# A change to a kernel

A Trainium2 kernel in raw Bass. Each change is traced through the code before it is run; then its result is given, and at the end why.

## The inputs

From the reference program:

~~~python
D_MODEL = 1024
BATCH = 1
SEQ = 1024
DEPTH = 1
HEAD_DIM = 64
N_ATT_HEADS = 6
N_KV_GROUPS = 2
ATT_WIDTH = N_ATT_HEADS * HEAD_DIM
KV_WIDTH = N_KV_GROUPS * HEAD_DIM
N_IDX_HEADS = 8
IDX_DIM = 32
TOPK_MAX = 256
Q_BLOCK = 128
CONV_CHANNELS = 384
SHORT_CONV_K = 3
N_CROSS_HEADS = 4
CROSS_WIDTH = N_CROSS_HEADS * HEAD_DIM
MEM_LEN = 256
N_BRANCHES = 3
D_FF = 2816
FFN_CONV_K = 3
ROPE_THETA = 500000.0
ROPE_FRACTION = 4
NORM_EPS = 1e-6
PROJ_SIZES = (ATT_WIDTH, KV_WIDTH, KV_WIDTH, N_IDX_HEADS * IDX_DIM, IDX_DIM, N_IDX_HEADS,
              3 * CONV_CHANNELS, CROSS_WIDTH, N_BRANCHES * D_MODEL)
PROJ_WIDTH = sum(PROJ_SIZES)
N_MIXERS = 2
N_MEM = 256
MEM_HEADS = 4
MEM_HD = 64
SB_HEADS = 12
SB_HD = 64
SB_BLOCK = 128
HG_HEADS = 6
HG_DK = 128
HG_DV = 128
HG_CHUNK = 64
D_FF_2 = 4 * D_MODEL
D_MIX = SB_HEADS * SB_HD + MEM_HEADS * MEM_HD
SB_PROJ = 3 * SB_HEADS * SB_HD + MEM_HEADS * MEM_HD
N_LAYERS_A = (DEPTH + N_MIXERS - 1) // N_MIXERS
LN_EPS = 1e-5
def setup_inputs(seed=0):
    out = dict(first_inputs(seed))
    for name, value in second_inputs(seed + 1).items():
        if name != "x":
            out[name + "_2"] = value
    return out
def setup_inputs(seed=0):
    import zlib
    import numpy as np
    out = dict(_drawn_inputs(seed))
    spreads = {}
    factors = {'b_gate': 8.0, 'g_mem': 8.0, 'g_ffn': 4.074, 'g_final': 2.702, 'ln_ffn_b_2': 2.782}
    for name, (base, spread) in spreads.items():
        noise = np.random.default_rng([zlib.crc32(name.encode()), seed]).standard_normal(out[name].shape)
        drawn = base * np.exp(spread * noise) if base else spread * noise
        out[name] = __import__('jax').numpy.asarray(drawn.astype(out[name].dtype))
    for name, factor in factors.items():
        out[name] = (out[name] * factor).astype(out[name].dtype)
    return out
~~~

## The kernel

This version passes the check below. Parts that the changes do not touch are left out, as marked.

~~~python
from contextlib import ExitStack
import numpy as np
import concourse.bass as bass
from concourse import mybir
F32 = mybir.dt.float32
F32R = mybir.dt.float32r
ACT = mybir.ActivationFunctionType
ALU = mybir.AluOpType
AX = mybir.AxisListType
P = 128
S = 1024
D = 1024
KB = D // P
TB = S // P
MEM = 256
HD = 64
ATT_H, GROUPS = 6, 2
IDX_H, IDX_D = 8, 32
TOPK = 256
# ... lines 20 to 26 left out
SCALE = HD ** -0.5
IDX_SCALE = (IDX_H * IDX_D) ** -0.5
NEG = -1e30
TAKEN = -3e38
# ... lines 31 to 42 left out
T_FF = T_WO + KB
FULL, REST = FB // FG, FB % FG
# ... lines 45 to 54 left out
FF_USES = 2 * FG + KB
U_KV2 = T_FF + FULL * FF_USES
# ... lines 57 to 63 left out
for _name, _n in (("g_mix", KB), ("g_mem", KB), ("g_ffn", KB), ("g_final", KB), ("ln1_g", KB),
                  ("ln1_b", KB), ("ln2_g", KB), ("ln2_b", KB), ("b_gate", 3 * KB), ("taps_short", 9),
                  ("pick_wi", IDX_H), ("taps_ff", 6 * FB)):
    SMALL[_name] = _at
# ... lines 68 to 75 stand in the diff
HEAD_STEPS = 12
PAIR_STEPS = 2 * HEAD_STEPS
STICK_STEPS = SB_H * HEAD_STEPS
TURN_LAG, PV_LAG = 6, 8
# ... lines 80 to 87 left out
    for _n in range(24):
# ... lines 89 to 98 left out
def score_at(i):
    return P * (i * (i + 1) // 2)
# ... lines 101 to 104 left out
def build(nc, io, out):
    with ExitStack() as ctx:
        base = (nc.sbuf_base + 31) // 32 * 32
        def at(name, shape, dtype, kib):
            return nc.alloc_sbuf_tensor_at(name, shape, dtype, offset=base + int(kib * 1024))
        def sem(name):
            return ctx.enter_context(nc.semaphore(name))
        def pair(name):
            return [sem(f"{name}{s}") for s in range(2)]
# ... lines 114 to 118 left out
        T = at("T", [P, 4, S], F32, 88)
        mats = {name: at(name, [P, P], F32, 104 + 0.5 * n) for n, name in enumerate(MATRICES)}
        ident, ones = mats["ident"], mats["ones"]
# ... lines 122 to 125 left out
        Y0 = 112
        k_f = at("k_f", [P, S], F32, Y0)
        q_f = at("q_f", [P, 3, S], F32, Y0 + 4)
        v_f = at("v_f", [P, TB, P], F32, Y0 + 16)
        score = at("score", [P, score_at(TB)], F32, Y0 + 20)
# ... lines 131 to 145 left out
        qi_hi, qi_lo = (at(n, [P, 2, IDX_S], F32R, 88 + 6 * m) for m, n in enumerate(("qi_hi", "qi_lo")))
        ki_hi, ki_lo = (at(n, [P, S], F32R, Y0 + 98 + 4 * m) for m, n in enumerate(("ki_hi", "ki_lo")))
        stack_in = at("stack_in", [P, 4 * STACK], F32, Y0 + 36)
        stack_mats = at("stack_mats", [P, 4, STACK], F32R, Y0 + 106)
        ki_stack = at("ki_stack", [P, S], F32R, Y0 + 46)
        qi_stack = at("qi_stack", [P, IDX_H, IDX_S], F32R, Y0 + 50)
        yc_hi = at("yc_hi", [P, 3, S], F32R, Y0 + 74)
# ... lines 153 to 161 stand in the diff
        qc2_f = at("qc2_f", [P, 2, S], F32, Y0 + 38)
        y2_f = at("y2_f", [P, KB, S], F32, Y0 + 38)
        qs_hi, qs_lo, ks = (at(n, [P, 3, S], F32R, Y0 + 12 * m) for m, n in enumerate(("qs_hi", "qs_lo", "ks")))
# ... lines 165 to 169 left out
        out_low = at("out_low", [HD, 2, 512], F32, Y0 + 104)
        stay = [at(f"stay{n}", [P, 512], F32, kib) for n, kib in enumerate((96, 98, 100, 102, 107, Y0 + 36, Y0 + 108))]
# ... lines 172 to 175 left out
        row_max, neg_max = tiny[:, 0:8], tiny[:, 8:16]
        row_sum, inv_sum = tiny[:, 16:24], tiny[:, 24:32]
# ... lines 178 to 181 left out
        dense = ctx.enter_context(nc.psum_tensor("dense", [P, 2, S], F32))
        side = ctx.enter_context(nc.psum_tensor("side", [P, 2, S], F32))
        weights_loaded = [sem(f"weights_loaded{r}") for r in range(RAW)]
        weights_rounded, weights_split = sem("weights_rounded"), sem("weights_split")
        tile_done, first_done = sem("tile_done"), sem("first_of_two_done")
        sums_free = pair("sums_free")
        consts_in, tables_in, x_back, out_stored = sem("consts_in"), sem("tables_in"), sem("x_back"), sem("out_stored")
        x_loaded = [sem(f"x_loaded{c}") for c in range(4)]
        mem_loaded, mem2_loaded = sem("mem_loaded"), sem("mem2_loaded")
        met = {e: sem(f"met_{e}") for e in ("pe", "act", "dve")}
        squares, added, summed = sem("squares_ready"), sem("squares_added"), sem("residuals_summed")
        sum_ready, own_ready = sem("sum_ready"), sem("own_sums_ready")
        std_ready, diag_ready, spread_ready = sem("std_ready"), sem("diagonals_ready"), sem("spread_ready")
        scaled, shifted = sem("scaled_ready"), sem("shifted_ready")
        centred, mean_ready = sem("centred_ready"), sem("mean_ready")
        parts = {n: (sem(n + "_rounded"), sem(n + "_split")) for n in (
            "h", "mem", "ym", "yc", "ya", "merged", "h2", "hidden", "x2", "mem2", "y2", "x3", "hidden2")}
        yc_ready = sem("conv_out_ready")
        turned, roped, turn_free = sem("proj_turned"), sem("proj_rotated"), pair("turn_free")
        idx_round, idx_split, stacked, stack_copied = (sem("index_rounded"), sem("index_split"), sem("index_stacked"),
                                                       sem("index_stack_copied"))
        idx_ready, rel_ready, rel_used = sem("index_products"), sem("relu_ready"), sem("relu_used")
# ... lines 204 to 209 stand in the diff
        att_sums, att_free, merged_sum = sem("att_out_ready"), pair("att_out_free"), sem("merged_ready")
        tap_ready, taps_done, acted = sem("first_tap_ready"), sem("taps_done"), sem("hidden_gate_ready")
        product_ready, squared = sem("hidden_product_ready"), sem("hidden_squared")
        v_copied, v_turned, v_rounded, v_split = (sem("stick_values_copied"), sem("stick_values_turned"),
                                                  sem("stick_values_rounded"), sem("stick_values_split"))
        half_done = sem("stick_half_done")
        q_rounded, q_split, k_rounded, k_split = (sem("stick_q_rounded"), sem("stick_q_split"), sem("stick_k_rounded"),
                                                  sem("stick_k_split"))
        z_ready, stay_ready, scanned, w_ready = (sem("z_ready"), sem("stay_ready"), sem("stay_scanned"),
                                                 sem("stick_weights_ready"))
        w_turned, w_round, w_split = sem("stick_weights_turned"), sem("stick_weights_rounded"), sem("stick_weights_split")
        pv_done, low_ready, y_copied = sem("stick_pv_done"), sem("stick_low_parts_ready"), sem("stick_heads_copied")
        x_spilled, x_returned = sem("x_spilled"), [sem(f"x_returned{n}") for n in range(2)]
        spill_gate = nc.dram_tensor("spill_gate", [KB, P, S], F32).ap()
# ... lines 224 to 229 stand in the diff
            return side[:, 0, 512 * (m % 2) + c0:512 * (m % 2) + 512]
        def z_bank(n):
            return side[:, 1, 512 * (n % 2):512 * (n % 2) + chunk(n)[5]]
        def project_bank(p, c, half):
            return dense[:, 1 if p == 0 and c == 1 else 0, 512 * half:512 * half + 512]
# ... lines 235 to 242 left out
        def meet(eng, me, count):
            count[0] += 1
            eng.drain().then_inc(met[me], 1)
            for other in met:
                if other != me:
                    eng.wait_ge(met[other], count[0])
# ... lines 249 to 273 left out
        def _(pool):
            def split(t, r, loads):
                pool.wait_ge(weights_loaded[r], loads)
                pool.tensor_tensor(w_hi[:, r % 2, :], raw[:, r, :], zero[:, 0:1].broadcast_to([P, D]), ALU.add).then_inc(weights_rounded, 1)
# ... lines 278 to 281 left out
            pool.drain()
# ... lines 283 to 298 left out
            def split_part(t, part):
# ... lines 300 to 311 left out
                done = pool.tensor_tensor(w_lo[:, t % 2, half], raw[:, t % RAW, half], w_hi[:, t % 2, half].bitcast(F32),
                                          ALU.subtract)
                if part == 3:
                    done.then_inc(weights_split, 1)
            def stick_steps():
                for n in range(STICK_STEPS):
                    w, width = weights_of(n), chunk(n)[5]
                    pool.wait_ge(scanned, n + 1)
                    pool.tensor_tensor(w[:, 0:width - 1], w[:, 0:width - 1], stay[n % STRIPS][:, 1:width], ALU.mult
                                       ).then_inc(w_ready, 1)
                    if n in SPLIT_W:
# ... lines 323 to 328 stand in the diff
                pool.tensor_tensor(ya_lo[:, :, cols], ya_f[:, :, cols], ya_hi[:, :, cols].bitcast(F32), ALU.subtract
                                   ).then_inc(parts["ya"][1], 1)
            split_tiles(T_ATT + 2, T_KV2)
            for t in range(T_KV2, T_KV2 + 4):
                pool.wait_ge(weights_rounded, t + 1)
                pool.tensor_tensor(w_lo[:, t % 2, :], raw[:, t % RAW, :], w_hi[:, t % 2, :].bitcast(F32), ALU.subtract
# ... lines 335 to 339 left out
        def _(pe):
            met_n, norm_n = [0], {"sq": 0, "added": 0, "summed": 0, "diag": 0}
# ... lines 342 to 358 left out
            def tile(t, u, hi=a_hi, lo=a_lo, blocks=KB, width=S, at_block=0, ready=None, i=0, per=(0, 0),
# ... lines 360 to 364 left out
                product(t % 2, halves(dense, s, width), hi, lo, blocks, at_block, ready).then_inc(done, 1)
# ... lines 366 to 428 left out
            for t in range(T_KI, T_MEM):
# ... lines 430 to 435 left out
                if t == 2:
# ... lines 437 to 444 left out
                    for b in range(TB):
                        last = pe.matmul(side[:, 0, b * IDX_H:b * IDX_H + IDX_H], T[:, 0, b * P:b * P + P],
                                         small[:, SMALL["pick_wi"]:SMALL["pick_wi"] + IDX_H], start=True, stop=True,
                                         skip_group_check=True)
# ... lines 449 to 492 left out
            def probs_turn(n, n0, blocks):
                pe.wait_ge(lg_p, n0 + n + 1)
                if n >= 2:
                    pe.wait_ge(lg_oc, n0 + n - 1)
                for b in range(blocks):
                    last = pe.transpose(dense[:, n % 2, b * P:b * P + P], T[:, n % 2, b * P:b * P + P], ident[:, :])
                last.then_inc(lg_t, 1)
            def memory(u_kv, qc, n0):
                emptied(pe, u_kv + 2)
                emptied(pe, u_kv + 3)
                for mt in range(2):
                    for j in range(2):
                        last = pe.transpose(side[:, 0, mt * MEM + j * P:mt * MEM + j * P + P],
                                            vm_t[:, j, mt * P:mt * P + P], ident[:, :])
                last.then_inc(mturned, 1)
                meet(pe, "pe", met_n)
                for n in range(TB + 2):
                    if n < TB:
                        if n >= 2:
                            pe.wait_ge(lg_exp, n0 + n - 1)
                        for h in range(4):
                            o = 512 * (h % 2) + MEM * (h // 2)
                            r = slice(HD * (h % 2), HD * (h % 2) + HD)
                            last = pe.matmul(side[:, n % 2, o:o + MEM], qc[r, h // 2, n * P:n * P + P], km_f[r, h // 2, :],
                                             start=h < 2, stop=True, skip_group_check=True)
                        last.then_inc(lg_ready, 1)
                    if 1 <= n <= TB:
                        probs_turn(n - 1, n0, KB)
                    if n >= 2:
                        b = n - 2
                        pe.wait_ge(lg_tc, n0 + b + 1)
                        for h in range(4):
                            q = 2 * (h % 2) + h // 2
                            for mt in range(2):
                                last = pe.matmul(dense[:, b % 2, h * P:h * P + P], vm_f[:, mt, h // 2 * P:h // 2 * P + P],
                                                 T[:, 2 + b % 2, (2 * q + mt) * P:(2 * q + mt) * P + P],
                                                 start=h == 0 and mt == 0, stop=mt == 1, skip_group_check=True)
                        last.then_inc(lg_o, 1)
                meet(pe, "pe", met_n)
# ... lines 532 to 534 left out
            def gate_blocks(i):
                for j in range(2):
                    for c in range(4):
# ... lines 538 to 540 left out
                        else:
                            if isinstance(i, int) and j == 0:
                                pe.wait_ge(parts["yc"][1], 3)
                                pe.wait_ge(parts["ym"][1], 2)
                            tile(t, t, hi=yc_hi, lo=yc_lo, blocks=3, i=i, per=(8, 8), done=first_done)
                            if not isinstance(i, int):
                                pe.wait_ge(branch_free[j], i)
# ... lines 548 to 574 stand in the diff
                t = T_ATT + n
                tile(t, t, hi=ya_hi, lo=ya_lo, blocks=3, done=first_done)
                if n >= 2:
                    pe.wait_ge(att_free[n % 2], n // 2)
                product(t % 2, halves(side, n % 2), ya_hi, ya_lo, 3, at_block=3).then_inc(tile_done, 1)
            for n in range(KB):
                if n == 0:
                    two_tiles(T_WO, T_WO, parts["merged"][1], lag=4)
# ... lines 583 to 610 left out
            h2 = parts["h2"][1]
            hidden = parts["hidden"][1]
            repeat(pe, FULL, feed(T_FF, T_FF, 2 * FG, hidden, FG, (FF_TILES, FF_USES), h2, 0))
            for n in range(4):
                tile(T_KV2 + n, U_KV2 + n, hi=m_hi, lo=m_lo, width=MEM, ready=parts["mem2"][1] if n == 0 else None)
            feed(T_REST, U_REST, 2 * REST, hidden, REST, (0, 0), None, FULL * FG)(0)
            rms()
# ... lines 618 to 624 stand in the diff
                    if half == 0:
                        pe.wait_ge(weights_split, t + 1)
                    if c == 0 and p:
                        pe.wait_ge(v_split, 2 * p - 1 + half)
# ... lines 629 to 632 left out
                o, x = project_bank(p, c, half), slice(512 * half, 512 * half + 512)
# ... lines 634 to 646 left out
            def scores(n):
# ... lines 648 to 660 left out
                pe.matmul(z, qs_lo[:, s, q], ks[:, s, k], start=False, stop=True, skip_group_check=True).then_inc(z_ready, 1)
# ... lines 662 to 670 left out
            def values(u):
                head, kind, b = u // HEAD_STEPS, u % HEAD_STEPS // 4, 3 - u % 4
                c0, kb = P * b if kind < 2 else 0, b + 4 * (kind == 1)
                first = u % 4 == 0 and kind < 2
# ... lines 675 to 681 left out
                pe.matmul(o, sv[:, head % 3, kb, :], wt_lo[:, u % 2, c0:512], start=False, stop=group_end(u) is not None,
                          skip_group_check=True).then_inc(pv_done, 1)
# ... lines 684 to 713 left out
        def _(act):
            met_n, norm_n = [0], {"added": 0, "own": 0, "scaled": 0}
# ... lines 716 to 762 left out
            for t in range(2):
                act.activation(qi_hi[:, t, :], qi_f[:, t, TOPK:S], ACT.Copy).then_inc(idx_round, 1)
            for n in range(IDX_H + 1):
                act.wait_ge(stacked, n + 1)
                act.activation(ki_stack[0:STACK, :] if n == 0 else qi_stack[0:STACK, n - 1, :],
                               side[0:STACK, n % 2, 0:S if n == 0 else IDX_S], ACT.Copy).then_inc(stack_copied, 1)
            for n in range(IDX_STEPS):
# ... lines 770 to 773 left out
                act.activation(T[:, n % 2, 0:P * (i + 1)], side[:, n % 2, 0:P * (i + 1)], ACT.Relu).then_inc(rel_ready, 1)
# ... lines 775 to 777 left out
            def memory(yf, y0, n0):
                meet(act, "act", met_n)
                for n in range(TB + 2):
                    if n < TB:
                        act.wait_ge(lg_max, n0 + n + 1)
                        if n >= 2:
                            act.wait_ge(lg_t, n0 + n - 1)
                        for q in range(4):
                            e = 4 * (n % 2) + q
                            last = act.activation(T[:, n % 2, q * MEM:q * MEM + MEM], side[:, n % 2, q * MEM:q * MEM + MEM],
                                                  ACT.Exp, bias=neg_max[:, e:e + 1], scale=SCALE,
                                                  accum_out=row_sum[:, e:e + 1])
                        last.then_inc(lg_exp, 1)
                    if 1 <= n <= TB:
                        copy_turned(n - 1, n0, S)
                    if n >= 2:
                        b = n - 2
                        act.wait_ge(lg_o, n0 + b + 1)
                        heads = dense[:, b % 2, 0:512].rearrange("p (j e q) -> p j e q", j=2, e=2)
                        for e in range(2):
                            r = slice(HD * e, HD * e + HD)
                            last = act.activation(yf[r, y0:y0 + 2, b * P:b * P + P], heads[r, :, e, :], ACT.Copy)
                        last.then_inc(lg_oc, 1)
            def copy_turned(n, n0, width):
                act.wait_ge(lg_t, n0 + n + 1)
                if n >= 2:
                    act.wait_ge(lg_o, n0 + n - 1)
                act.activation(T[:, 2 + n % 2, 0:width], dense[:, n % 2, 0:width], ACT.Copy).then_inc(lg_tc, 1)
            memory(ym_f, 0, 0)
            act.drain()
# ... lines 808 to 813 stand in the diff
                if j:
                    act.wait_ge(conv_used, j)
                act.activation(T[:, 0, :], dense[:, t % 2, :], ACT.Copy).then_inc(sums_free[t % 2], 1)
                act.wait_ge(yc_ready, j + 1)
                act.activation(yc_hi[:, j, :], T[:, 2, :], ACT.Copy).then_inc(parts["yc"][0], 1)
            def gate_blocks(i):
                first = isinstance(i, int)
                for j in range(2):
                    t = T_GATE + 4 * j
                    for c in range(3):
                        b = SMALL["b_gate"] + 3 * j + c
                        act.activation(bias_now[:, :], small[:, b:b + 1] if first else small[:, bass.ds(i * 6 + b, 1)], ACT.Copy)
                        act.drain()
# ... lines 827 to 834 left out
                        act.drain()
                        if c == 0:
                            act.dma_start(spill_gate[bass.ds(i * 2 + j, 1)].rearrange("a p s -> p (a s)")
                                          if not first else spill_gate[j], T[:, j, :]).then_inc(gate_spilled[j], 16)
                    act.wait_ge(part_ready, i * 2 + (j + 1))
                    act.dma_start(spill_part[bass.ds(i * 2 + j, 1)].rearrange("a p s -> p (a s)")
                                  if not first else spill_part[j], gates[:, 2 * j, :]).then_inc(part_spilled[j], 16)
# ... lines 842 to 845 left out
            meet(act, "act", met_n)
            def fetch(j):
                act.dma_start(back[:, 2 * (j % 2), :], spill_gate[j]).then_inc(fetched[j % 2], 16)
# ... lines 849 to 873 stand in the diff
                    fetch(j + 2)
                act.activation(a_hi[:, j, :], T[:, j % 2, :], ACT.Copy).then_inc(parts["merged"][0], 1)
                if j in (KB // 2 - 2, KB - 2):
                    half = slice(0, KB // 2) if j < KB // 2 else slice(KB // 2, KB)
# ... lines 878 to 882 left out
            act.activation(m_hi[:, :, :], m_in[:, :, :], ACT.Copy).then_inc(parts["mem2"][0], 1)
            def gated(i, t0, n_f, f0, per):
                cols = SMALL["taps_ff"] + 6 * f0
                act.drain()
                act.activation(taps_act[:, 0:6 * n_f], small[:, bass.ds(i * (6 * FG) + cols, 6 * n_f)]
                               if not isinstance(i, int) else small[:, cols:cols + 6 * n_f], ACT.Copy)
                act.drain()
                for f in range(n_f):
                    for c in range(2):
# ... lines 892 to 895 left out
                        if f >= 2 or not isinstance(i, int) or f0:
                            act.wait_ge(parts["hidden"][1] if c == 0 else product_ready, i * FG + (f0 + f - 1))
                        act.activation(T[:, slot, :], dense[:, u % 2, :], ACT.Copy,
                                       scale=taps_act[:, 6 * f + 3 * c + 2:6 * f + 3 * c + 3]).then_inc(tap_ready, 1)
# ... lines 900 to 902 left out
                    act.activation(b_hi[:, f, :], T[:, 2 * (f % 2), :], ACT.Copy).then_inc(parts["hidden"][0], 1)
            gu = [T_FF]
            repeat(act, FULL, lambda i: gated(i, T_FF, FG, 0, FF_TILES))
            for n in range(5):
                if n < 4:
# ... lines 908 to 911 left out
                    act.activation(w_hi[:, t % 2, :], raw[:, t % RAW, :], ACT.Copy).then_inc(weights_rounded, 1)
                if n:
                    memory_copy(T_KV2 + n - 1, U_KV2 + n - 1, n - 1, None)
# ... lines 915 to 917 left out
            root(TB, EPS_RMS)
            round_scaled(a_hi, lambda k: x_res[:, k, :], "x2")
            for n in range(2):
# ... lines 921 to 927 stand in the diff
                src, x = project_bank(p, 0, half), slice(512 * half, 512 * half + 512)
                if half:
                    act.wait_ge(tile_done, T_SB + 3 * p + 1)
                else:
                    act.wait_ge(half_done, 3 * p + 1)
                for e in range(2):
                    if 2 * p + e >= 3:
                        act.wait_ge(z_ready, HEAD_STEPS * (2 * p + e - 2))
                    for d in range(2):
                        last = act.activation(qs_hi[HD * d:HD * d + HD, (2 * p + e) % 3, x], src[HD * e:HD * e + HD, :], ACT.Copy,
                                              scale=SCALE)
# ... lines 939 to 949 left out
            def copy_values(p, half):
# ... lines 951 to 954 left out
                act.activation(sv_t[:, 512 * half:512 * half + 512], project_bank(p, 2, half), ACT.Copy).then_inc(v_copied, 1)
# ... lines 956 to 1016 left out
        def _(dve):
            met_n, norm_n = [0], {"sum": 0, "std": 0, "shift": 0, "sq": 0, "added": 0, "summed": 0, "centred": 0}
# ... lines 1019 to 1125 left out
            for n in range(IDX_STEPS):
                i, h = TOPK // P + n // IDX_H, n % IDX_H
                w = P * (i + 1)
                sc = score[:, score_at(i):score_at(i) + w]
                dve.wait_ge(rel_ready, n + 1)
                if h == 0:
                    dve.tensor_scalar(sc, T[:, n % 2, 0:w], wi_f[:, i, h:h + 1], None, ALU.mult).then_inc(rel_used, 1)
                else:
                    dve.drain()
                    dve.scalar_tensor_tensor(sc, T[:, n % 2, 0:w], wi_f[:, i, h:h + 1], sc, ALU.mult, ALU.add
                                             ).then_inc(rel_used, 1)
            dve.drain()
# ... lines 1138 to 1140 left out
            dve.drain()
            def topk_round():
                for i in range(TOPK // P, TB):
                    dve.max(best[:, i - TOPK // P, :], score[:, score_at(i):score_at(i + 1)])
                dve.drain()
                for i in range(TOPK // P, TB):
                    sc = score[:, score_at(i):score_at(i + 1)]
                    dve.match_replace(sc, best[:, i - TOPK // P, :], sc, TAKEN)
                dve.drain()
            def memory(n0, layer):
                dve.wait_ge(mturned, layer + 1)
                dve.tensor_copy(vm_f[:, :, :], side[:, 0, 0:512].rearrange("p (m d) -> p m d", m=2))
                meet(dve, "dve", met_n)
                for n in range(TB):
                    e = 4 * (n % 2)
                    dve.wait_ge(lg_ready, n0 + n + 1)
                    dve.tensor_reduce(row_max[:, e:e + 4], side[:, n % 2, :].rearrange("p (q m) -> p q m", q=4), AX.X,
                                      ALU.max)
                    dve.drain()
                    dve.tensor_scalar(neg_max[:, e:e + 4], row_max[:, e:e + 4], -SCALE, None, ALU.mult
                                      ).then_inc(lg_max, 1)
                    dve.wait_ge(lg_exp, n0 + n + 1)
                    dve.reciprocal(inv_sum[:, e:e + 4], row_sum[:, e:e + 4])
                    dve.drain()
                    for q in range(4):
                        pq = T[:, n % 2, q * MEM:q * MEM + MEM]
                        last = dve.tensor_scalar(pq, pq, inv_sum[:, e + q:e + q + 1], None, ALU.mult)
                    last.then_inc(lg_p, 1)
            memory(0, 0)
# ... lines 1170 to 1175 stand in the diff
                    topk_round()
                emptied(dve, t)
                dve.wait_ge(tile_done, t + 2)
                dve.tensor_tensor(T[:, 1, :], dense[:, (t + 1) % 2, :], T[:, 0, :], ALU.mult
                                  ).then_inc(sums_free[(t + 1) % 2], 1)
                dve.drain().then_inc(conv_used, 1)
                dve.tensor_scalar(T[:, 2, :], T[:, 1, :], par("taps_short", 3 * j + 2), None, ALU.mult)
                for d in (1, 2):
                    dve.drain()
                    dve.scalar_tensor_tensor(T[:, 2, d:S], T[:, 1, 0:S - d], par("taps_short", 3 * j + 2 - d), T[:, 2, d:S],
                                             ALU.mult, ALU.add)
                dve.drain()
# ... lines 1188 to 1190 left out
                dve.drain().then_inc(yc_ready, 1)
                low((yc_hi[:, j, :], yc_lo[:, j, :]), j, T[:, 2, :], "yc", j + 1)
            def gate_blocks(i):
                for j in range(2):
# ... lines 1195 to 1201 left out
                    dve.tensor_tensor(g1, dense[:, (t + 3) % 2, :], g1, ALU.mult).then_inc(sums_free[(t + 3) % 2], 1)
                    dve.wait_ge(tile_done, i * 8 + (t + 4))
                    dve.tensor_tensor(g2, side[:, j, :], g2, ALU.mult).then_inc(branch_free[j], 1)
# ... lines 1205 to 1229 stand in the diff
                    t, m = T_ATT + j // 2, j // 2
                    src = dense[:, t % 2, :] if j % 2 == 0 else side[:, m % 2, :]
                    if j >= 2:
                        dve.wait_ge(parts["merged"][1], j - 1)
# ... lines 1234 to 1240 left out
                    dve.drain()
# ... lines 1242 to 1258 left out
            dve.wait_ge(parts["mem2"][0], 1)
            for k in range(KB):
                dve.tensor_tensor(m_lo[:, k, :], m_in[:, k, :], m_hi[:, k, :].bitcast(F32), ALU.subtract
                                  ).then_inc(parts["mem2"][1], 1)
# ... lines 1263 to 1277 left out
            def gated(i, t0, u0, n_f, f0, per, n0, behind=None):
                cols = SMALL["taps_ff"] + 6 * f0
                dve.drain()
                dve.tensor_copy(taps_dve[:, 0:6 * n_f], small[:, bass.ds(i * (6 * FG) + cols, 6 * n_f)]
                                if not isinstance(i, int) else small[:, cols:cols + 6 * n_f])
                dve.drain()
                for f in range(n_f):
                    for c in range(2):
                        u, slot = u0 + 2 * f + c, 2 * (f % 2) + c
                        dve.wait_ge(tap_ready, i * (2 * FG) + (2 * (f0 + f) + c + 1))
                        for d in (1, 2):
# ... lines 1289 to 1291 left out
                            if d == 1:
                                dve.drain()
                        last.then_inc(sums_free[u % 2], 1)
                        dve.drain().then_inc(taps_done, 1)
                    g, v = T[:, 2 * (f % 2), :], T[:, 2 * (f % 2) + 1, :]
                    dve.wait_ge(acted, i * FG + (f0 + f + 1))
                    dve.tensor_tensor(g, g, v, ALU.mult).then_inc(product_ready, 1)
                    dve.wait_ge(parts["hidden"][0], i * FG + (f0 + f + 1))
                    dve.tensor_tensor(b_lo[:, f, :], g, b_hi[:, f, :].bitcast(F32), ALU.subtract
                                      ).then_inc(parts["hidden"][1], 1)
                down(i, t0 + 2 * n_f, u0 + 2 * n_f, per, n0, behind)
            repeat(dve, FULL, lambda i: gated(i, T_FF, T_FF, FG, 0, FF_TILES, 12))
            gated(0, T_REST, U_REST, REST, FULL * FG, 0, 12 + FULL * KB // 2, behind=lambda n: add_square(n - 1))
# ... lines 1305 to 1311 stand in the diff
            dve.drain()
            def take_q(p, half):
                src, x = project_bank(p, 0, half), slice(512 * half, 512 * half + 512)
                dve.wait_ge(q_rounded, 2 * p + half + 1)
                for e in range(2):
                    r, s = slice(HD * e, HD * e + HD), (2 * p + e) % 3
                    for d in range(2):
                        last = dve.scalar_tensor_tensor(qs_lo[HD * d:HD * d + HD, s, x], src[r, :], SCALE,
                                                        qs_hi[r, s, x].bitcast(F32), ALU.mult, ALU.subtract)
# ... lines 1321 to 1347 left out
            for n in range(STICK_STEPS + PV_LAG + 1):
                e = n - PV_LAG - 1
                if e >= 0 and group_end(e) is not None:
                    head, th = group_end(e) // 2, group_end(e) % 2
                    dve.wait_ge(low_ready, group_end(e) + 1)
                    dve.tensor_tensor(y2_f[HD * (head % 2):HD * (head % 2) + HD, head // 2, 512 * th:512 * th + 512],
                                      out_bank(th)[0:HD, :], out_low[:, th, :], ALU.add).then_inc(y_copied, 1)
# ... lines 1355 to 1440 left out
        at = 0
# ... lines 1442 to 1519 left out
    same, to = r[:, None] % IDX_D == np.arange(STACK)[None, :] % IDX_D, np.arange(STACK)[None, :] // IDX_D
    c["stack_mats"] = np.concatenate([same * np.isin(to, g) for g in ((0, 1), (2,), (0, 2), (1,))], axis=1)
    tab = np.zeros((P, 4, S), np.float32)
    for n, half in ((0, 4), (2, 8)):
# ... lines 1524 to 1563 left out
~~~

## The check

Each version is built for the chip and then run in the instruction-level simulator with its race detector on. The run must end, and the outputs must be finite and agree with the reference within bounds. A version can fail by a data race, a semaphore race, a deadlock, NaN or inf, wrong values, a read of memory that it has not written, or a refusal by the build. The simulator fills memory that was never written with NaN and refuses most reads of bytes that still belong to an earlier tile. The race detector takes semaphore waits and drains, with what follows from them, as order. Queue order serves between TensorE's matmuls and transposes, except in the row-tile case below; on another engine it does not order a compute instruction's write after an earlier compute instruction's read, whatever the distance. It also counts as data races, when nothing orders them, two engines on one PSUM bank and 32-partition quadrant, reads included; two matmuls from different row tiles of one tiling mode into one bank and quadrant; and two Pool instructions in which different Q7 cores both read or both write the same 16 partitions, the cores being counted from each operand's start partition. A wait on an engine's compute instruction covers its earlier compute instructions. Most reads of SBUF or PSUM bytes last written under another tensor's name are refused, padding included.

## Change 1, to the kernel above

~~~diff
--- before.py
+++ after.py
@@ -68,8 +68,19 @@
     _at += _n
 SMALL_N = _at
 IDX_STEPS = (TB - TOPK // P) * IDX_H
-DSA_PLAN = [(i, h) for i in range(TB) for h in range(ATT_H)]
+DSA_PLAN = [(i, g) for i in range(TB) for g in range(GROUPS)]
 DSA_STEPS = len(DSA_PLAN)
+REP = ATT_H // GROUPS
+DSA_KEYS = [(s, kb) for s, (i, g) in enumerate(DSA_PLAN) for kb in range(i + 1)]
+DSA_X0 = [DSA_KEYS.index((s, 0)) for s in range(DSA_STEPS)] + [len(DSA_KEYS)]
+DSA_LEAD, DSA_LAG = 3, 2
+def bound_at(s, j):
+    first, last = DSA_X0[s - 2] - 1, DSA_X0[s - 1] - 2
+    return first + (last - first) * j // (REP - 1)
+BOUND_AT = {}
+for _n in range(REP * DSA_LEAD, REP * DSA_STEPS):
+    BOUND_AT.setdefault(bound_at(_n // REP, _n % REP), []).append(_n)
+DUP_AT = {bound_at(s, 0) - 1: s for s in range(DSA_LEAD + 1, DSA_STEPS)}
 IDX_S = S - TOPK
 STACK = 3 * IDX_D
 MATRICES = ("ident", "ones", "swap_att", "swap_idx", "rep_ki", "rep_swap_ki", "causal_q", "strict_q")
@@ -153,9 +164,19 @@
         yc_lo = at("yc_lo", [P, 3, S], F32R, Y0 + 86)
         gates = at("gates", [P, 4, S], F32, Y0 + 38)
         ya_f = at("ya_f", [P, 3, S], F32, Y0 + 38)
-        ya_hi = at("ya_hi", [P, 3, S], F32R, Y0 + 50)
-        ya_lo = at("ya_lo", [P, 3, S], F32R, Y0 + 62)
-        back = at("back", [P, 4, S], F32, Y0 + 74)
+        ya_hi = at("ya_hi", [P, 3, S], F32R, Y0 + 58)
+        ya_lo = at("ya_lo", [P, 3, S], F32R, Y0 + 70)
+        back = at("back", [P, 4, S], F32, Y0 + 82)
+        k_stack = at("k_stack", [P, GROUPS, S], F32R, Y0 + 98)
+        v_ones = [at(f"v_ones{g}", [P, TB, P], F32, Y0 + (54, 106)[g]) for g in range(GROUPS)]
+        mask_r = at("mask_r", [P, score_at(TB)], F32R, Y0 + 20)
+        att_w = at("att_weights", [P, 4, REP * P], F32, 24)
+        qd_hi, qd_lo = (at(n, [P, 4, REP, P], F32R, 30 + 6 * m) for m, n in enumerate(("qd_hi", "qd_lo")))
+        masked_out = at("masked_logits", [P, 2, S], F32, 42)
+        ident3 = at("ident3", [P, REP, P], F32R, 50)
+        bound_row = at("bound_row", [1, 2, REP * P], F32R, 52)
+        one_row = at("one_row", [1, P], F32R, 55)
+        att_inv = at("att_inverse", [HD, 2, REP * P], F32, 56)
         x_res = at("x_res", [P, KB, S], F32, Y0)
         b_hi = at("b_hi", [P, FG, S], F32R, Y0 + 38)
         b_lo = at("b_lo", [P, FG, S], F32R, Y0 + 54)
@@ -204,6 +225,12 @@
         mturned = sem("mem_values_turned")
         lg_ready, lg_max, lg_exp, lg_p = sem("logits_ready"), sem("row_max_ready"), sem("exp_ready"), sem("probs_ready")
         lg_t, lg_tc, lg_o, lg_oc = (sem("probs_turned"), sem("probs_copied"), sem("heads_ready"), sem("heads_copied"))
+        kv_round, kv_split, picked, masked = sem("kv_rounded"), sem("kv_split"), sem("keys_picked"), sem("masks_ready")
+        dup_round, dup_split = sem("queries_rounded"), sem("queries_split")
+        d_ready, d_max, d_neg = sem("bound_logits_ready"), sem("row_bound_ready"), sem("bounds_negated")
+        d_row, d_rowc = sem("bound_rows_turned"), sem("bound_rows_copied")
+        d_logits, d_exp, d_out = sem("att_logits_ready"), sem("att_weights_ready"), sem("att_values_done")
+        d_inv, d_copied = sem("att_inverse_ready"), sem("att_heads_copied")
         conv_used = sem("conv_gate_used")
         part_ready, branch_free = sem("partial_ready"), pair("branch_free")
         gate_spilled, part_spilled, fetched = pair("gate_spilled"), pair("partial_spilled"), pair("fetched")
@@ -224,6 +251,14 @@
         spill_x = nc.dram_tensor("spill_x", [P, KB, S], F32).ap()
         spill_part = nc.dram_tensor("spill_part", [KB, P, S], F32).ap()
         block = ctx.enter_context(nc.Block())
+        def att_logit_bank(x):
+            return dense[:, 0, 512 * (x % 2):512 * (x % 2) + REP * P]
+        def att_out_bank(s):
+            return dense[:, 1, 512 * (s % 2):512 * (s % 2) + REP * P]
+        def bound_bank(s):
+            return side[0:1, (REP * s + REP - 1) % 2, 0:REP * P]
+        def group_rows(g):
+            return slice(HD * g, HD * g + HD)
         def out_bank(kind, c0=0):
             return dense[:, 1, 512 * (kind > 0) + c0:512 * (kind > 0) + 512]
         def turn_bank(m, c0=0):
@@ -323,6 +358,10 @@
                         t, part = SPLIT_W[n]
                         split_part(T_SB + t, part)
             split_tiles(RAW, T_ATT + 2)
+            pool.wait_ge(picked, 1)
+            for i in range(TOPK // P, TB):
+                sc = slice(score_at(i), score_at(i + 1))
+                pool.tensor_scalar(mask_r[:, sc], score[:, sc], TAKEN / 2, NEG, ALU.is_gt, ALU.mult).then_inc(masked, 1)
             for i in range(TB):
                 cols = slice(i * P, i * P + P)
                 pool.wait_ge(parts["ya"][0], i + 1)
@@ -548,27 +587,57 @@
                             product(t % 2, halves(side, j), ym_hi, ym_lo, 2, at_block=3).then_inc(tile_done, 1)
             repeat(pe, 4, gate_blocks)
             meet(pe, "pe", met_n)
-            for n in range(DSA_STEPS + 2):
-                if n < DSA_STEPS:
-                    i, h = DSA_PLAN[n]
-                    r = slice(HD * (h // 3), HD * (h // 3) + HD)
-                    if n >= 2:
-                        pe.wait_ge(lg_max, TB + n - 1)
-                    for c in range(0, P * (i + 1), 512):
-                        e = min(P * (i + 1), c + 512)
-                        last = pe.matmul(side[:, n % 2, c:e], q_f[r, h % 3, i * P:i * P + P], k_f[r, c:e], start=True,
-                                         stop=True)
-                    last.then_inc(lg_ready, 1)
-                if 1 <= n <= DSA_STEPS:
-                    probs_turn(n - 1, TB, DSA_PLAN[n - 1][0] + 1)
+            pe.wait_ge(kv_split, GROUPS)
+            def bound_logits(n):
+                s, j = n // REP, n % REP
+                i, g = DSA_PLAN[s]
+                pe.wait_ge(dup_split, s + 1)
                 if n >= 2:
-                    b = n - 2
-                    i = DSA_PLAN[b][0]
-                    pe.wait_ge(lg_tc, TB + b + 1)
-                    for kb in range(i + 1):
-                        last = pe.matmul(dense[:, b % 2, 0:P], v_f[:, kb, :], T[:, 2 + b % 2, kb * P:kb * P + P],
-                                         start=kb == 0, stop=kb == i)
-                    last.then_inc(lg_o, 1)
+                    pe.wait_ge(d_max, n - 1)
+                if n >= REP + 1 and j == 1:
+                    pe.wait_ge(d_rowc, s)
+                for c in range(0, P * (i + 1), 512):
+                    e = min(P * (i + 1), c + 512)
+                    last = pe.matmul(side[:, n % 2, c:e], qd_hi[:, s % 4, j, :], k_stack[:, g, c:e], start=True, stop=True)
+                last.then_inc(d_ready, 1)
+                if j == REP - 1:
+                    pe.wait_ge(d_neg, s + 1)
+                    for h in range(REP):
+                        e = REP * (s % 2) + h
+                        last = pe.matmul(bound_bank(s)[:, h * P:h * P + P], neg_max[:, e:e + 1], ident[:, :], start=True,
+                                         stop=True, skip_group_check=True)
+                    last.then_inc(d_row, 1)
+            def att_logits(x):
+                s, kb = DSA_KEYS[x]
+                i, g = DSA_PLAN[s]
+                keys = slice(kb * P, kb * P + P)
+                if kb == 0:
+                    pe.wait_ge(d_rowc, s + 1)
+                    pe.wait_ge(masked, max(0, i - 1) + 1)
+                if x >= 2:
+                    pe.wait_ge(d_exp, x - 1)
+                o = att_logit_bank(x)
+                pe.matmul(o, k_stack[:, g, keys], qd_hi[:, s % 4, :, :], start=True, stop=False)
+                pe.matmul(o, k_stack[:, g, keys], qd_lo[:, s % 4, :, :], start=False, stop=False)
+                pe.matmul(o, mask_r[:, score_at(i) + kb * P:score_at(i) + kb * P + P], ident3[:, :, :], start=False, stop=False)
+                pe.matmul(o, one_row[:, :], bound_row[:, s % 2, :], start=False, stop=True).then_inc(d_logits, 1)
+            def att_values(x):
+                s, kb = DSA_KEYS[x]
+                i, g = DSA_PLAN[s]
+                if kb == 0 and s >= 2:
+                    pe.wait_ge(d_copied, s - 1)
+                pe.wait_ge(d_exp, x + 1)
+                pe.matmul(att_out_bank(s), v_ones[g][:, kb, :], att_w[:, x % 4, :], start=kb == 0, stop=kb == i
+                          ).then_inc(d_out, 1)
+            for n in range(REP * DSA_LEAD):
+                bound_logits(n)
+            for x in range(len(DSA_KEYS) + DSA_LAG):
+                if x < len(DSA_KEYS):
+                    att_logits(x)
+                for n in BOUND_AT.get(x, ()):
+                    bound_logits(n)
+                if x >= DSA_LAG:
+                    att_values(x - DSA_LAG)
             meet(pe, "pe", met_n)
             pe.wait_ge(parts["ya"][1], TB)
             for n in range(KB // 2):
@@ -618,7 +687,7 @@
             two_tiles(T_MEM2, U_MEM2, parts["x2"][1])
             emptied(pe, U_MEM2)
             emptied(pe, U_MEM2 + 1)
-            memory(U_KV2, qc2_f, TB + DSA_STEPS)
+            memory(U_KV2, qc2_f, TB)
             def project(p, c, half, begin, end):
                 t = T_SB + 3 * p + c
                 if begin == 0:
@@ -808,6 +877,11 @@
             for k in range(2):
                 act.activation(ym_hi[:, k, :], ym_f[:, k, :], ACT.Copy).then_inc(parts["ym"][0], 1)
             meet(act, "act", met_n)
+            for g in range(GROUPS):
+                act.activation(k_stack[group_rows(g), g, :], k_f[group_rows(g), :], ACT.Copy).then_inc(kv_round, 1)
+            for g in range(GROUPS):
+                act.activation(v_ones[g][:, :, 0:HD], v_f[:, :, HD * g:HD * g + HD], ACT.Copy)
+                act.activation(v_ones[g][:, :, HD:P], v_f[:, :, HD * g:HD * g + HD], ACT.Copy, bias=1.0, scale=0.0)
             for j in range(3):
                 t = T_CONV + 3 * j
                 act.wait_ge(tile_done, t + 1)
@@ -849,25 +923,43 @@
                 act.dma_start(back[:, 2 * (j % 2) + 1, :], spill_part[j]).then_inc(fetched[j % 2], 16)
             fetch(0)
             fetch(1)
+            def att_high(i):
+                act.wait_ge(d_copied, GROUPS * (i + 1))
+                act.activation(ya_hi[:, :, i * P:i * P + P], ya_f[:, :, i * P:i * P + P], ACT.Copy).then_inc(parts["ya"][0], 1)
+            def round_queries(s):
+                i, g = DSA_PLAN[s]
+                if s >= 4:
+                    act.wait_ge(d_logits, DSA_X0[s - 3])
+                for half in (g, 1 - g):
+                    last = act.activation(qd_hi[group_rows(half), s % 4, :, :], q_f[group_rows(g), :, i * P:i * P + P], ACT.Copy)
+                last.then_inc(dup_round, 1)
+            def copy_bounds(s):
+                act.wait_ge(d_row, s + 1)
+                if s >= 2:
+                    act.wait_ge(d_logits, DSA_X0[s - 1])
+                act.activation(bound_row[:, s % 2, :], bound_bank(s), ACT.Copy).then_inc(d_rowc, 1)
+            for s in range(DSA_LEAD + 1):
+                round_queries(s)
+            for s in range(DSA_LEAD - 1):
+                copy_bounds(s)
+            for x in range(len(DSA_KEYS) + DSA_LAG + 1):
+                if x < len(DSA_KEYS):
+                    act.wait_ge(d_logits, x + 1)
+                    if x >= 4:
+                        act.wait_ge(d_out, x - 3)
+                    act.activation(att_w[:, x % 4, :], att_logit_bank(x), ACT.Exp, scale=SCALE).then_inc(d_exp, 1)
+                if x + 1 in DSA_X0[1:DSA_STEPS - 1]:
+                    copy_bounds(DSA_X0.index(x + 1) + 1)
+                if x in DUP_AT:
+                    round_queries(DUP_AT[x])
+                e = x - DSA_LAG - 1
+                if e >= 0 and e + 1 in DSA_X0:
+                    s = DSA_X0.index(e + 1) - 1
+                    if s % GROUPS == 1 and s > 1:
+                        att_high(s // GROUPS - 1)
+            att_high(TB - 1)
+            meet(act, "act", met_n)
             act.dma_start(m_in[:, :, :], io["mem2_t"]).then_inc(mem2_loaded, 16)
-            for n in range(DSA_STEPS + 2):
-                if n < DSA_STEPS:
-                    w, e = P * (DSA_PLAN[n][0] + 1), n % 8
-                    act.wait_ge(lg_max, TB + n + 1)
-                    act.activation(T[:, n % 2, 0:w], T[:, n % 2, 0:w], ACT.Exp, bias=neg_max[:, e:e + 1], scale=SCALE,
-                                   accum_out=row_sum[:, e:e + 1]).then_inc(lg_exp, 1)
-                if 1 <= n <= DSA_STEPS:
-                    copy_turned(n - 1, TB, P * (DSA_PLAN[n - 1][0] + 1))
-                if n >= 2:
-                    i, h = DSA_PLAN[n - 2]
-                    r = slice(HD * (h // 3), HD * (h // 3) + HD)
-                    act.wait_ge(lg_o, TB + n - 1)
-                    act.activation(ya_f[r, h % 3, i * P:i * P + P], dense[r, n % 2, 0:P], ACT.Copy).then_inc(lg_oc, 1)
-                    if h == ATT_H - 1:
-                        act.wait_ge(lg_oc, TB + n - 1)
-                        act.activation(ya_hi[:, :, i * P:i * P + P], ya_f[:, :, i * P:i * P + P], ACT.Copy
-                                       ).then_inc(parts["ya"][0], 1)
-            meet(act, "act", met_n)
             for j in range(KB):
                 act.wait_ge(merged_sum, j + 1)
                 if j + 2 < KB:
@@ -921,7 +1013,7 @@
                 memory_copy(T_MEM2 + n, U_MEM2 + n, 4 + n, qc2_f)
             act.wait_ge(parts["x2"][1], KB)
             act.dma_start(spill_x, x_res[:, :, :]).then_inc(x_spilled, 16)
-            memory(y2_f, 6, TB + DSA_STEPS)
+            memory(y2_f, 6, TB)
             act.wait_ge(x_spilled, 16)
             meet(act, "act", met_n)
             def take_q(p, half):
@@ -1170,6 +1262,12 @@
             for k in range(2):
                 low((ym_hi[:, k, :], ym_lo[:, k, :]), k, ym_f[:, k, :], "ym", k + 1)
             meet(dve, "dve", met_n)
+            for g in range(GROUPS):
+                dve.wait_ge(kv_round, g + 1)
+                dve.tensor_tensor(k_stack[group_rows(1 - g), g, :], k_f[group_rows(g), :],
+                                  k_stack[group_rows(g), g, :].bitcast(F32), ALU.subtract).then_inc(kv_split, 1)
+            dve.tensor_scalar(mask_r[:, 0:score_at(2)], score[:, 0:score_at(2)], NEG / 2, NEG, ALU.is_lt, ALU.mult
+                              ).then_inc(masked, 1)
             for j in range(3):
                 t = T_CONV + 3 * j
                 with dve.Fori(0, 3 if j == 2 else 2):
@@ -1205,25 +1303,52 @@
                     dve.drain()
                     dve.tensor_tensor(g1, g1, g2, ALU.add).then_inc(part_ready, 1)
             repeat(dve, 4, gate_blocks)
-            sc = score[:, score_at(2):score_at(TB)]
-            dve.tensor_scalar(sc, sc, TAKEN / 2, NEG, ALU.is_gt, ALU.mult)
+            dve.drain().then_inc(picked, 1)
             meet(dve, "dve", met_n)
-            for n in range(DSA_STEPS):
-                i, e = DSA_PLAN[n][0], n % 8
+            def split_queries(s):
+                i, g = DSA_PLAN[s]
+                dve.wait_ge(dup_round, s + 1)
+                for half in (g, 1 - g):
+                    last = dve.tensor_tensor(qd_lo[group_rows(half), s % 4, :, :], q_f[group_rows(g), :, i * P:i * P + P],
+                                             qd_hi[group_rows(g), s % 4, :, :].bitcast(F32), ALU.subtract)
+                last.then_inc(dup_split, 1)
+            def bound(n):
+                s, e = n // REP, REP * (n // REP % 2) + n % REP
+                i = DSA_PLAN[s][0]
                 w = P * (i + 1)
-                dve.wait_ge(lg_ready, TB + n + 1)
-                if n >= 2:
-                    dve.wait_ge(lg_t, TB + n - 1)
-                dve.tensor_tensor_reduce(out=T[:, n % 2, 0:w], in0=side[:, n % 2, 0:w],
-                                         in1=score[:, score_at(i):score_at(i) + w], scale=1.0, scalar=TAKEN, op0=ALU.add,
-                                         op1=ALU.max, accum_out=row_max[:, e:e + 1])
-                dve.drain()
-                dve.tensor_scalar(neg_max[:, e:e + 1], row_max[:, e:e + 1], -SCALE, None, ALU.mult).then_inc(lg_max, 1)
-                dve.wait_ge(lg_exp, TB + n + 1)
-                dve.reciprocal(inv_sum[:, e:e + 1], row_sum[:, e:e + 1])
-                dve.drain()
-                dve.tensor_scalar(T[:, n % 2, 0:w], T[:, n % 2, 0:w], inv_sum[:, e:e + 1], None, ALU.mult
-                                  ).then_inc(lg_p, 1)
+                dve.wait_ge(d_ready, n + 1)
+                dve.wait_ge(masked, max(0, i - 1) + 1)
+                dve.tensor_tensor_reduce(out=masked_out[:, n % 2, 0:w], in0=side[:, n % 2, 0:w],
+                                         in1=mask_r[:, score_at(i):score_at(i) + w].bitcast(F32), scale=1.0, scalar=TAKEN, op0=ALU.add,
+                                         op1=ALU.max, accum_out=row_max[:, e:e + 1]).then_inc(d_max, 1)
+                if n % REP == REP - 1:
+                    e -= REP - 1
+                    dve.drain()
+                    if s >= 2:
+                        dve.wait_ge(d_row, s - 1)
+                    dve.tensor_scalar(neg_max[:, e:e + REP], row_max[:, e:e + REP], -1.0, None, ALU.mult).then_inc(d_neg, 1)
+            for n in range(REP):
+                dve.tensor_copy(ident3[:, n, :], ident[:, :])
+            dve.tensor_copy(one_row[:, :], ones[0:1, :])
+            for s in range(DSA_LEAD + 1):
+                split_queries(s)
+            for n in range(REP * DSA_LEAD):
+                bound(n)
+            for x in range(len(DSA_KEYS) + DSA_LAG + 1):
+                for n in BOUND_AT.get(x, ()):
+                    bound(n)
+                if x in DUP_AT:
+                    split_queries(DUP_AT[x])
+                e = x - DSA_LAG - 1
+                if e >= 0 and e + 1 in DSA_X0:
+                    s = DSA_X0.index(e + 1) - 1
+                    i, g = DSA_PLAN[s]
+                    dve.wait_ge(d_out, e + 1)
+                    dve.reciprocal(att_inv[:, s % 2, :], att_out_bank(s)[HD:P, :])
+                    dve.drain()
+                    dve.tensor_tensor(ya_f[group_rows(g), :, i * P:i * P + P],
+                                      att_out_bank(s)[0:HD, :].rearrange("p (j q) -> p j q", j=REP),
+                                      att_inv[:, s % 2, :].rearrange("p (j q) -> p j q", j=REP), ALU.mult).then_inc(d_copied, 1)
             meet(dve, "dve", met_n)
             for j in range(KB + 1):
                 if j < KB:
@@ -1305,7 +1430,7 @@
             add_square(KB - 1)
             inverse_std(TB)
             scale_all(lambda k: x_res[:, k, :], lambda k: x_res[:, k, :], "g_final", "x2", a_hi, a_lo, S)
-            memory(TB + DSA_STEPS, 1)
+            memory(TB, 1)
             meet(dve, "dve", met_n)
             for n, name in enumerate(("ident", "strict_q")):
                 dve.tensor_copy(stick_mats[:, n, :], mats[name][:, :])
~~~

### Trace

1. Hunks in order.
- Constants: `DSA_PLAN` becomes 16 steps (i, g); `DSA_KEYS` has 72 entries; `DSA_X0` = 0,1,2,4,6,9,12,16,20,25,30,36,42,49,56,64,72; `BOUND_AT`, `DUP_AT`.
- SBUF: `ya_hi`, `ya_lo`, `back` move; new `k_stack`, `v_ones`, `mask_r`, `att_w`, `qd_hi/lo`, `masked_out`, `ident3`, `bound_row`, `one_row`, `att_inv`.
- Sixteen new semaphores.
- PSUM helpers: logits in `dense[:,0]`, outputs in `dense[:,1]`, bound row in `side[0:1]`.
- Pool: builds `mask_r` from `score`; `picked`, `masked`.
- PE: new attention loop; `memory` offset becomes TB.
- ACT: `k_stack`, `v_ones`; query rounding, Exp, bound copies; `m_in` load moved.
- DVE: low half of `k_stack`, first masks, bounds, normalisation.

2. SBUF map in KiB above Y0: `mask_r` 20–38, `ya_f` 38–50, `v_ones[0]` 54–58, `ya_hi` 58–70, `ya_lo` 70–82, `back` 82–98, `k_stack` 98–106, `v_ones[1]` 106–110. The top is 222 KiB plus `base`; `stay` at Y0+108 with 2 KiB already reaches 222, so nothing grows. Do the early writes hit live data? `gates` spans 38–54 and `yc` 74–98, both clear. `ki_*`, `qi_stack` and `stack_mats` served the index phase, which precedes the meet. The `ym_*` and `m_in` addresses are left out. The low area (24–59) is first written after the gate meet.

3. `mask_r` aliases `score`. DVE rewrites columns 0–383 early, in place; `topk_round` touches only 384 upward. Pool waits `picked`, which a drain raises, then reads each `score` segment and writes it as `mask_r`. Does anything read `score` after its rename? No printed line does. `masked`: DVE gives 1, Pool 2–7. For i=0,1 the wait is 1, i=2 waits 2, i=7 waits 7. Could two producers meet wait 1? Pool's increments follow `picked`, whose drain follows DVE's increment, so the order is fixed. Each Pool instruction spans partitions 0–127 on both operands, so every core keeps its own 16.

4. Counters. Removing the old block removes 48 increments each of `lg_*`, with their waits; all three `memory` calls now use TB. `emptied` and `copy_turned` remain in `memory`. `parts["ya"][0]`: `att_high` runs at s=3,5,…,15 for i=0..6, then i=7, giving 8. `att_high(7)` waits `d_copied` ≥16, and DVE's last x is 74, e=71, s=15. The counts agree.

5. Schedule. `bound_at(3,·)`: first 0, last 0, so n=9,10,11 at x=0. s=4: first 1, last 2, giving 1,1,2. s=5: 3,3,4. s=15: 48,51,54. `DUP_AT` = {0:4, 2:5, 5:6, 8:7, …}. ACT `copy_bounds`: 0,1 in the prologue, 2 at x=0, 3 at x=1, 4 at x=3, 15 at x=55.

Is there a cycle? PE `bound_logits(10)` at x=0 waits `d_rowc` ≥3. ACT reaches `copy_bounds(2)` after Exp(0), which needs `d_logits` 1; `att_logits(0)` was issued first, and `d_row` 3 came in the prologue. At x=1, n=12 waits `dup_split` 5. ACT `round_queries(4)` at x=0 waits `d_logits` 1, and DVE `split_queries(4)` follows bounds 9–11. n=13 waits `d_rowc` 4; `copy_bounds(3)` waits `d_logits` ≥2, already issued. For s=6, the first bound is at x=5, j=1 at x=6 waits `d_rowc` 6, and `copy_bounds(5)` at ACT x=5 needs `d_logits` 6 and `d_row` 6 (PE x=4). DVE at x=3 runs bounds 15,16 and then waits `d_out` 1, raised at PE x=2. `att_values(2)` at x=4 waits `d_copied` 1; DVE needs only PE x=3. The PE x=4 bound n=17 waits `d_neg` 6, which DVE issues at x=4 after that copy. No cycle forms.

6. `side` banks. The bound row of s uses slot (3s+2)%2, the slot of n=3s+2. PE waits `d_neg` s+1, which follows the drained reduce of that slot. The next PE write there is n=3s+4, which is j=1 of s+1 and waits `d_rowc` ≥ s+1. DVE's reduce of 3s+4 follows `d_ready`, hence ACT's copy; n=3s+3 uses the other slot, other banks. The guard `n >= REP + 1` includes n=4. All bound matmuls are K=128, one row tile. Three `start=True` matmuls on disjoint columns accumulate nothing, which the Trainium skill, "PSUM — Partial Sum Buffer", allows, since only bits are cleared.

7. `dense` banks. Logit bank x%2 is rewritten after `d_exp` ≥x−1. The fourth matmul has K=1 into the same bank: is it a different row tile of one tiling mode? It starts at partition 0, in another tile size, so the rule does not apply. Out bank s%2 is rewritten after `d_copied` ≥s−1 and read after `d_out`. `att_w` slot x%4 waits `d_out` ≥x−3, covering value matmul x−4.

8. `qd` slots. `round_queries(s)` waits `d_logits` ≥X0[s−3], the last logit of s−4; the earlier bound matmuls are covered. DVE's read of `qd_hi` for s−4 preceded `dup_split`, which PE awaited. `qd_lo` follows `dup_round`. `bound_row` waits X0[s−1], the last reader of s−2.

9. DVE same-queue reuse. `masked_out` slot and `row_max`: reduce n waits `d_ready` n+1, and PE waited `d_max` n−1. Is `row_max[e]` overwritten at s+2 after the `neg_max` read at s? PE waited `d_neg` s+1 before later bounds, which orders it. `neg_max` rewriting waits `d_row` s−1. `att_inv` at s against the multiply at s−2: the drain of s−1 lies between. `ident3` and `one_row` are covered by `dup_split`. `v_ones` is covered by later ACT increments and the meet. `ya_f` over `gates`: `fetch` reads the spills; the waits on the spill semaphores are left out.

10. Operand legality. `kv_split` inputs `k_f[group_rows(g)]` and `k_stack[group_rows(g)]` start on the same partition, and only the output shifts; `split_queries` is alike. The final multiply has one PSUM input at partition 0 and `att_inv` at 0. The reduce has one PSUM input. The `v_ones` copy uses float bias 1.0 and scale 0.0 on finite `v_f`. The float32r stationary `one_row` has 128 columns, and the moving width 384 is even. On further float32r limits the Trainium skill does not say.

11. Values. `k_stack[:, g]` stacks k_hi and k_lo; `qd` holds the same q part in both halves, so the two matmuls give (q_hi+q_lo)·(k_hi+k_lo). `mask_r` block as lhsT [queries, keys] against `ident3` gives the mask transposed for three heads. The bound is −max unscaled, and Exp applies SCALE to the sum, so the best key is near exp(0) and the sum is nonzero. Masked entries give exp(−1.25e29)=0. For i<2 `is_lt NEG/2` keeps entries at NEG; the causal lines are left out. Rows HD:P of the output hold the sums, and `ya_f[group_rows(g), j]` matches head 3g+j.

12. Weighing. No printed line yields a fault. The riskiest new access is the bound row in `side`, closed by `pe.wait_ge(d_neg, s + 1)` and `pe.wait_ge(d_rowc, s)`. Remaining risk lies in unseen addresses and builder rules. The version should pass.

Verdict before the run: it passes the check (chance of passing: 66 in 100).

### Result

The version passed the check.

## Why change 1 passed

A near version read memory that it had not written, or went out of bounds:

~~~text
RuntimeError: Attempt to read data for sbuf tensor score_69 (id: 26) accessed memory that's potentially conflicting with
  - mask_r_103 (line 120, 
~~~

From that version to this one:

~~~diff
--- before.py
+++ after.py
@@ -1320,5 +1320,5 @@
                 dve.wait_ge(masked, max(0, i - 1) + 1)
                 dve.tensor_tensor_reduce(out=masked_out[:, n % 2, 0:w], in0=side[:, n % 2, 0:w],
-                                         in1=score[:, score_at(i):score_at(i) + w], scale=1.0, scalar=TAKEN, op0=ALU.add,
+                                         in1=mask_r[:, score_at(i):score_at(i) + w].bitcast(F32), scale=1.0, scalar=TAKEN, op0=ALU.add,
                                          op1=ALU.max, accum_out=row_max[:, e:e + 1]).then_inc(d_max, 1)
                 if n % REP == REP - 1:
~~~

`mask_r` is allocated at `Y0 + 20`, the same address as `score`. Its bytes are rewritten in two places: DVE's `tensor_scalar(mask_r[:, 0:score_at(2)], ...)` covers columns 0 to 383, and Pool covers the segments i = 2 to 7 after `pool.wait_ge(picked, 1)`. From then on the bytes were last written under the name `mask_r`. The deciding rule comes from the check: most reads of SBUF or PSUM bytes last written under another tensor's name are refused.

The near version's `bound` still read `in1=score[:, score_at(i):score_at(i) + w]` after `dve.wait_ge(masked, max(0, i - 1) + 1)`, so it read renamed bytes through the old name. Its message names that pair of tensors: a read of `score_69` conflicting with `mask_r_103`. The message does not name the instruction; the reduce is the only line that differs, and the first such read is likely n = 0, i = 0. This version reads `mask_r[...].bitcast(F32)`, and PE's `att_logits` also reads `mask_r` behind the same `masked` wait.

Both forms address the same bytes as float32 after the same wait, so the near version would likely compute the same on a chip (not run). The pass settles nothing about the chip.

The trace in hindsight. Step 3 decided it: it saw that `mask_r` aliases `score`, asked whether anything reads `score` after the rename, and found no printed line that does. Step 5 is false in one list: `DUP_AT` maps `bound_at(s, 0) - 1` to s, and `bound_at(6, 0)` is 5 and `bound_at(7, 0)` is 8, so it begins {0:4, 2:5, 4:6, 7:7}, not {0:4, 2:5, 5:6, 8:7}. The cycle check of that step uses neither wrong entry. Step 2 rested on left-out `ym_*` and `m_in` addresses, step 9 on left-out spill waits, step 11 on left-out causal lines. Step 7's reading of the K=1 matmul as another tiling mode and step 10's float32r legality were guesses. Apart from that reading of the tiling mode, the pass settles these for the build and the simulator only. Step 12 ranked the bound row in `side` as riskiest; the near run failed on the alias of step 3.

To carry over. When a change allocates a new name over an existing tensor's address and rewrites the bytes in place, as `mask_r` over `score`, list every later reader and check that each uses the name that last wrote those bytes and is ordered after that write by semaphore waits or drains, with what follows from them.
